# A change to a kernel

A Trainium2 kernel in raw Bass. Each change is traced through the code before it is run; then its result is given, and at the end why.

## The inputs

From the reference program:

~~~python
D_MODEL = 1024
BATCH = 1
SEQ = 512
DEPTH = 2
GRID_W = 64
CTX_LEN = 256
BRANCH_W = D_MODEL // 2
N_BRANCH = 3
M_HEADS = 4
M_DV = BRANCH_W // M_HEADS
M_DQK = M_DV // 2
M_CHUNK = 128
M_INIT = -1e30
POOL_GROUPS = 4
POOL_GC = BRANCH_W // POOL_GROUPS
POOL_WINDOWS = (2, 4, 8, 16)
NA_HEADS = 8
NA_DH = BRANCH_W // NA_HEADS
NA_KH = 8
NA_KW = 16
N_EXPERTS = 16
EXPERT_FF = D_MODEL
EC_FACTOR = 2
ROPE_BASE = 10000.0
RMS_EPS = 1e-6
N_MOD = 6
SPLIT_SIZES = (M_HEADS * M_DQK, M_HEADS * M_DQK, M_HEADS * M_DV, M_HEADS * M_DV, 4 * M_HEADS,
               POOL_GROUPS * POOL_GC, NA_HEADS * NA_DH, NA_HEADS * NA_DH, NA_HEADS * NA_DH,
               N_BRANCH * D_MODEL)
PROJ_W = sum(SPLIT_SIZES)
kernel_name = 'hybrid_mlstm_pool_natten_ecmoe_dit'
_drawn_inputs = setup_inputs
def setup_inputs(seed: int = 0) -> dict:
    key = jax.random.key(seed)
    ks = jax.random.split(key, 20)
    f32 = jnp.float32
    def nrm(k, shape, scale):
        return jax.random.normal(k, shape, f32) * scale
    D = D_MODEL
    lin = jnp.linspace(3.0, 6.0, M_HEADS, dtype=f32)
    gb_base = jnp.zeros((4, M_HEADS), f32).at[1].set(lin).at[3].set(lin)
    return {
        'x': nrm(ks[0], (BATCH, SEQ, D), 1.0),
        'c': nrm(ks[1], (BATCH, D), 1.0),
        'ctx': nrm(ks[2], (BATCH, CTX_LEN, D), 1.0),
        'c_ctx': nrm(ks[3], (D,), 1.0),
        'norm_gain': 1.0 + nrm(ks[4], (DEPTH, 4, D), 0.05),
        'ada_w': nrm(ks[5], (DEPTH, D, N_MOD * D), 0.5 * D ** -0.5),
        'ada_b': nrm(ks[6], (DEPTH, N_MOD * D), 0.02),
        'w_in': nrm(ks[7], (DEPTH, D, PROJ_W), D ** -0.5),
        'mlstm_gate_bias': gb_base[None] + nrm(ks[8], (DEPTH, 4, M_HEADS), 0.1),
        'pool_w': nrm(ks[9], (DEPTH, POOL_GROUPS, POOL_GC, POOL_GC), POOL_GC ** -0.5),
        'pool_scale': 1.0 + nrm(ks[10], (DEPTH, BRANCH_W), 0.1),
        'na_rpb': nrm(ks[11], (DEPTH, NA_HEADS, 2 * NA_KH - 1, 2 * NA_KW - 1), 0.1),
        'w_branch': nrm(ks[12], (DEPTH, N_BRANCH, BRANCH_W, D), BRANCH_W ** -0.5),
        'w_out': nrm(ks[13], (DEPTH, D, D), D ** -0.5),
        'router_w': nrm(ks[14], (DEPTH, D, N_EXPERTS), D ** -0.5),
        'w_gate': nrm(ks[15], (DEPTH, N_EXPERTS, D, EXPERT_FF), D ** -0.5),
        'w_up': nrm(ks[16], (DEPTH, N_EXPERTS, D, EXPERT_FF), D ** -0.5),
        'w_down': nrm(ks[17], (DEPTH, N_EXPERTS, EXPERT_FF, D), EXPERT_FF ** -0.5),
    }
def setup_inputs(seed=0):
    import zlib
    import numpy as np
    out = dict(_drawn_inputs(seed))
    spreads = {}
    factors = {'na_rpb': 3.789}
    for name, (base, spread) in spreads.items():
        noise = np.random.default_rng([zlib.crc32(name.encode()), seed]).standard_normal(out[name].shape)
        drawn = base * np.exp(spread * noise) if base else spread * noise
        out[name] = __import__('jax').numpy.asarray(drawn.astype(out[name].dtype))
    for name, factor in factors.items():
        out[name] = (out[name] * factor).astype(out[name].dtype)
    return out
~~~

## The kernel

This version passes the check below. Parts that the changes do not touch are left out, as marked.

~~~python
import concourse.bass as bass
from concourse import mybir
from contextlib import ExitStack
F32 = mybir.dt.float32
U32 = mybir.dt.uint32
ALU = mybir.AluOpType
ACT = mybir.ActivationFunctionType
AX = mybir.AxisListType
D, S, CTX, DEPTH = 1024, 512, 256, 2
TOK = S + CTX
P = 128
KD = D // P
LT, CT = S // P, CTX // P
NT = LT + CT
BW = D // 2
KB = BW // P
MH, DV, DK = 4, 128, 64
NH, DH = 8, 64
GW, ROWS = 64, 8
# ... lines 20 to 22 left out
NE, FF = 16, 1024
# ... lines 24 to 27 left out
RPW = 64
LCOL, CCOL = 8, 8 + S + 8
CI, CU, CL, CMF, CMB, CNM, CED, CCOS, CSIN = 0, 128, 256, 384, 512, 640, 768, 832, 1088
CW = 1344
def constants():
# ... lines 33 to 51 left out
    half = DK // 2
# ... lines 53 to 62 left out
def build(nc, A, out):
    ctx = ExitStack()
    with ctx:
        def sb(name, width, dt=F32, parts=P):
            return ctx.enter_context(nc.sbuf_tensor(name, [parts, width], dt))
        made = {}
        def sem(name):
            if name not in made:
                made[name] = ctx.enter_context(nc.semaphore(name))
            return made[name]
# ... lines 73 to 75 left out
        x_sb = sb("x_sb", NT * D)[:, :].rearrange("p (t d) -> p t d", t=NT)
        ring_lo = sb("ring_lo", 3 * SLOT)
        ZW = 29000
# ... lines 79 to 85 stand in the diff
            ap = area[0:parts, off:off + width]
            return ap.rearrange(pattern, **k) if pattern else ap
        ident = cst[:, CI:CI + P]
        tri_f, tri_b = cst[:, CU:CU + P], cst[:, CL:CL + P]
        mask_d = [cst[:, CMF:CMF + P], cst[:, CMB:CMB + P]]
        at = [0]
# ... lines 92 to 104 stand in the diff
        ss, rstd, = sm(NT), sm(NT)
        gw = sm(KD * 16, "p (k n) -> p k n", k=KD)
# ... lines 107 to 149 left out
        prT = [cut(zone, o + 512 * i, None, 512) for i in range(2)]; o += 1024
# ... lines 151 to 156 stand in the diff
        pB = cut(zone, o, "p (g t) -> p g t", 4 * PADW, g=4); o += 4 * PADW
# ... lines 158 to 169 left out
        affn = cut(zone, 24600, "p (t e) -> p t e", NT * NE, t=NT)
        affT = cut(zone, 24700, None, TOK, parts=NE)
# ... lines 172 to 190 stand in the diff
        v_dram = [dram(f"v_dram{l}", (S, BW)) for l in range(DEPTH)]
        xn_dram = [dram(f"xn_dram{l}", (TOK, D)) for l in range(DEPTH)]
        moe_dram = [dram(f"moe_dram{l}", (TOK, D)) for l in range(DEPTH)]
        units, filled = {}, [0] * 6
        def add(key, src, slot, pat, **k):
            filled[slot] += 1
            units[key] = (src, slot, filled[slot], pat, k)
        w_in, ada, wbr, wout = A["w_in"], A["ada_w"], A["w_branch"], A["w_out"]
        def kn512(w, c):
            return w[:, c:c + 512].rearrange("(k p) n -> p k n", p=P)
        moe_base = []
        for l in range(DEPTH):
            n = [0]
# ... lines 204 to 214 stand in the diff
                    nxt(("bg", b, j), kn512(w_in[l], C_BG + D * b + 512 * j))
# ... lines 216 to 219 left out
            for s in range(6):
                filled[s] += NE
# ... lines 222 to 230 stand in the diff
            return sem(f"w_ready{s}")
        released = {}
# ... lines 233 to 238 left out
        def TW(l):
            return P * nt(l)
        def streams(l):
# ... lines 242 to 247 stand in the diff
            us = [("L", hg, b, h4) for hg in range(2) for b in range(NB) for h4 in range(4)]
# ... lines 249 to 253 left out
        def _(pe):
            mm, tr = nc.tensor.matmul, nc.tensor.transpose
            def unit(key):
                src, slot, count, _, _ = units[key]
                pe.wait_ge(w_ready(slot), 16 * count)
# ... lines 259 to 264 stand in the diff
                ph = NPH * l
# ... lines 266 to 282 stand in the diff
                        if k == 0:
# ... lines 284 to 298 left out
                            pe.wait_ge(sem("proj_out"), l * PER["proj_out"] + g - 7)
# ... lines 300 to 302 left out
                        i.then_inc(sem("proj"), 1)
                    released[l, name] = ("proj", l * PER["proj"] + g)
                pe.wait_ge(sem("proj_out"), l * PER["proj_out"] + g - 7)
# ... lines 306 to 310 left out
                i.then_inc(sem("proj"), 1)
# ... lines 312 to 338 left out
                for st in range(6):
# ... lines 340 to 345 stand in the diff
                            a_rows(bank(0), r, c).then_inc(sem("m_arow"), 1)
# ... lines 347 to 352 left out
                                pe.wait_ge(sem("m_C"), l * PER["m_C"] + 2 * st + r - 1)
# ... lines 354 to 371 left out
                        if st < 5:
                            pe.wait_ge(sem("m_vw"), l * PER["m_vw"] + 2 * st + r + 1)
                            if 2 * st + r:
                                pe.wait_ge(sem("m_C"), l * PER["m_C"] + 2 * st + r)
                            for h in range(MH):
                                q0 = 64 * (h % 2)
# ... lines 378 to 383 stand in the diff
                    if t >= 2:
# ... lines 385 to 387 left out
                    i.then_inc(sem("oproj"), 1)
# ... lines 389 to 402 left out
                            pe.wait_ge(sem("np_out"), l * PER["np_out"] + g - 3)
# ... lines 404 to 408 left out
                        i.then_inc(sem("np"), 1)
# ... lines 410 to 412 left out
                    pe.wait_ge(sem("np_out"), l * PER["np_out"] + g - 3)
# ... lines 414 to 416 left out
                    i.then_inc(sem("np"), 1)
# ... lines 418 to 420 left out
                def scores(n):
# ... lines 422 to 426 left out
                    sp = bank(n % 2)
# ... lines 428 to 495 left out
                        pe.wait_ge(sem("mg_free"), l * PER["mg_free"] + bi * KD + (f + 1))
# ... lines 497 to 504 left out
                        i.then_inc(sem("mg_mm"), 1)
# ... lines 506 to 538 left out
                for t in range(nt(l)):
                    i = tr(PS[1][0:NE, t * P:(t + 1) * P], affn[:, t, :], ident)
# ... lines 541 to 548 stand in the diff
                    pe.sem_inc(sem("pe_turn"), 1)
                    for k in range(KD):
# ... lines 551 to 585 stand in the diff
        def _(act):
            A_ = nc.scalar.activation
            n_link = [0]
            def link(ins):
# ... lines 590 to 601 stand in the diff
                        link(A_(junk, src[:, t, :], ACT.Square, accum_out=ss[:, t:t + 1]))
                    act.drain()
                    A_(ss[:, 0:tiles], ss[:, 0:tiles], ACT.Sqrt, bias=epsc, scale=1.0 / D).then_inc(sem(f"{tag}_ss{l}"), 1)
                def norm_cols(tag, tiles, dst, which):
                    act.wait_ge(sem(f"{tag}_rstd{l}"), 1)
                    for t in range(0, tiles, 2):
                        A_(xn[:, t, :], x_sb[:, t, :], ACT.Copy, scale=rstd[:, t:t + 1]).then_inc(sem(f"{tag}_xn{l}"), 1)
                    for k in range(KD):
                        act.wait_ge(sem(f"{tag}_T{l}"), k + 1)
                        A_(dst[:, k, 0:S], PS[k % 4][:, 0:S], ACT.Identity, bias=cS[which][:, k, 0:1],
                           scale=cA[which][:, k, 0:1]).then_inc(sem(f"{tag}_colL{l}"), 1)
                if first:
                    act.wait_ge(sem("x_in"), 32)
# ... lines 615 to 620 left out
                        act.wait_ge(sem("proj"), l * PER["proj"] + g + 1)
                        if name == "qk":
                            A_(qk_tm[:, t, 0:256], bank(g % 8)[:, 0:256], ACT.Copy, scale=DK ** -0.5)
                            A_(qk_tm[:, t, 256:512], bank(g % 8)[:, 256:512], ACT.Copy).then_inc(sem("proj_out"), 1)
                        else:
                            A_(v_ext[:, t, :, 0:DV], bank(g % 8).rearrange("p (h n) -> p h n", h=MH), ACT.Copy)\
                                .then_inc(sem("proj_out"), 1)
# ... lines 628 to 642 left out
                for st in range(6):
                    for r in range(2):
                        c = (FW, BWD)[r][st]
                        if c < nt(l):
                            act.wait_ge(sem("m_dm"), l * PER["m_dm"] + u + 1)
                            A_(dmat, dmat, ACT.Exp).then_inc(sem("m_D"), 1)
# ... lines 649 to 654 stand in the diff
                    if t:
                        act.wait_ge(sem("hfin"), l * PER["hfin"] + t)
                    A_(osig, bank(t % 2), ACT.Sigmoid).then_inc(sem("osig"), 1)
                    act.wait_ge(sem("hss"), l * PER["hss"] + t + 1)
                    A_(hss, hss, ACT.Sqrt, bias=epsc, scale=1.0 / DV).then_inc(sem("hroot"), 1)
# ... lines 660 to 665 left out
                    act.wait_ge(sem("np"), l * PER["np"] + g + 1)
                    A_(knT[:, f, :], PS[g % 4][:, 0:TOK], ACT.Copy).then_inc(sem("np_out"), 1)
                    g += 1
                for f in range(KB):
                    act.wait_ge(sem("np"), l * PER["np"] + g + 1)
# ... lines 671 to 674 left out
                        .then_inc(sem("np_out"), 1)
                    g += 1
                for t in range(NT):
                    act.wait_ge(sem("np"), l * PER["np"] + g + 1)
# ... lines 679 to 681 left out
                        A_(vstage[t % 2], PS[g % 4][:, 0:512], ACT.Copy).then_inc(sem("np_out"), 1)
                    else:
                        A_(vctx[:, t - LT, :], PS[g % 4][:, 0:512], ACT.Copy).then_inc(sem("np_out"), 1)
# ... lines 685 to 717 left out
                        act.wait_ge(sem("mg_mm"), l * PER["mg_mm"] + bi * KD + (f + 1))
                        act.wait_ge(sem("mg_free"), l * PER["mg_free"] + bi * KD + (f + 1))
                        A_(sg[f % 2][:, 0:TW(l)], PS[(f % 2) * 2 + 1][:, 0:TW(l)], ACT.Sigmoid).then_inc(sem("mg_sg"), 1)
# ... lines 721 to 727 left out
                for t in range(nt(l)):
# ... lines 729 to 731 left out
                    A_(ss[:, t:t + 1], ss[:, t:t + 1], ACT.Sqrt, bias=epsc, scale=1.0 / D).then_inc(sem("yss"), 1)
# ... lines 733 to 736 left out
                A_(aexp[:, 0:nt(l)], aexp[:, 0:nt(l)], ACT.Exp).then_inc(sem("aexp"), 1)
                phase_end(act, ph + 12)
# ... lines 739 to 756 stand in the diff
                squares("n3", nt(l), xn)
        @block.vector
        def _(dve):
            V = nc.vector
            n_link = [0]
            def link(ins):
# ... lines 763 to 786 stand in the diff
                    dve.wait_ge(sem(f"{tag}_ss{l}"), 1)
                    link(V.reciprocal(rstd[:, 0:tiles], ss[:, 0:tiles]))
                    dve.sem_inc(sem(f"{tag}_rstd{l}"), 1)
# ... lines 790 to 801 left out
                    dve.wait_ge(sem("proj_out"), l * PER["proj_out"] + t + 1)
# ... lines 803 to 815 left out
                dve.wait_ge(sem("proj"), l * PER["proj"] + 13)
# ... lines 817 to 873 left out
                for st in range(6):
                    for r in range(2):
# ... lines 876 to 882 left out
                                .then_inc(sem("m_dm"), 1)
                            dve.wait_ge(sem("m_s"), l * PER["m_s"] + u + 1)
                            dve.wait_ge(sem("m_D"), l * PER["m_D"] + u + 1)
# ... lines 886 to 899 left out
                        if st < 5:
                            dve.wait_ge(sem("m_kv"), l * PER["m_kv"] + 2 * st + r + 1)
                            for q in range(2):
                                V.tensor_tensor(Cdec[64 * q:64 * q + 64], Cst[64 * q:64 * q + 64, r],
                                                xp2[64 * q:64 * q + 64, r, c, q::2].unsqueeze(2).to_broadcast([64, 2, 129]),
                                                ALU.mult)
# ... lines 906 to 911 stand in the diff
                        dve.wait_ge(sem("mtr"), l * PER["mtr"] + t)
                    hs = hsum[:, t, :].rearrange("p (h n) -> p h n", h=MH)
                    link(V.tensor_tensor(htmp, hsum[:, t, :], hsum[:, t, :], ALU.mult))
                    V.tensor_reduce(hss, htmp.rearrange("p (h n) -> p h n", h=MH), AX.X, ALU.add).then_inc(sem("hss"), 1)
# ... lines 916 to 923 left out
                ng = len(us) // 4
                def fin(grp):
                    kind, hg, b, _ = us[grp * 4]
                    dve.wait_ge(sem("a_otr"), l * PER["a_otr"] + grp + 1)
                    src = bank(6)[:, 0:256]
                    if kind == "L":
                        dst = brT[:, 2, 2 * hg:2 * hg + 2, 0:S].rearrange("p f (r b q) -> p f r b q", r=ROWS, b=NB)[:, :, :, b, ::-1]
                        src = src.rearrange("p (f r q) -> p f r q", f=2, r=ROWS)
                    else:
                        dst = brT[:, 2, 2 * hg:2 * hg + 2, S + b * P:S + (b + 1) * P]
                        src = src.rearrange("p (f q) -> p f q", f=2)
# ... lines 935 to 944 left out
                for n, (kind, hg, b, h4) in enumerate(us):
                    dve.wait_ge(sem("a_s"), l * PER["a_s"] + n + 1)
                    sp = bank(n % 2)
# ... lines 948 to 984 left out
                for gi, w in enumerate(WINDOWS):
                    src = (pA, pB)[gi % 2]
# ... lines 987 to 992 left out
                dve.drain().then_inc(sem("mg_free"), 2)
                with dve.Fori(0, 3) as bi:
                    for f in range(KD):
                        dve.wait_ge(sem("mg_sg"), l * PER["mg_sg"] + bi * KD + (f + 1))
                        dve.wait_ge(sem("mg_tfree"), l * PER["mg_tfree"] + bi * KD + (f + 1))
                        V.tensor_tensor(mtmp[f % 2][:, 0:TW(l)], sg[f % 2][:, 0:TW(l)], PS[(f % 2) * 2][:, 0:TW(l)],
                                        ALU.mult).then_inc(sem("mg_free"), 1)
# ... lines 1000 to 1016 left out
                dve.wait_ge(sem("aexp"), l * PER["aexp"] + 1)
# ... lines 1018 to 1023 left out
                for s, t0, cnt in streams(l):
                    rows = affT[:, t0:t0 + cnt]
                    for j in range(cnt // 64):
# ... lines 1027 to 1030 left out
                        if j < cnt // 64 - 1:
                            link(V.match_replace(rows, tv[:, o8:o8 + 8], rows, -1.0))
# ... lines 1033 to 1044 stand in the diff
                    ps = PS[0][:, :].rearrange("p (k c) -> p k c", k=KD)
# ... lines 1046 to 1052 left out
                    i.then_inc(sem("xeT"), 1)
                dve.drain().then_inc(sem("hid"), 1)
                dve.wait_ge(sem("xe_T"), l * PER["xe_T"] + 1)
# ... lines 1056 to 1075 stand in the diff
                link(V.reciprocal(rstd[:, 0:n_t], ss[:, 0:n_t]))
# ... lines 1077 to 1080 left out
                dve.sem_inc(sem(f"x_done{l}"), 1)
        @block.gpsimd
        def _(pool):
            G = nc.gpsimd
            pool.wait_ge(sem("const_in"), 16)
            for l in range(DEPTH):
                ph = NPH * l
                first = l == 0
# ... lines 1089 to 1096 left out
                            pool.wait_ge(sem("m_kv"), l * PER["m_kv"] + 2 * st + r)
                        G.tensor_tensor(vws, v_ext[:, c], xp1[:, r, c, :].unsqueeze(2).to_broadcast([P, MH, 129]), ALU.mult)\
                            .then_inc(sem("m_vw"), 1)
# ... lines 1100 to 1102 left out
                    pool.wait_ge(sem("np_out"), l * PER["np_out"] + 2 * KB + t + 1)
# ... lines 1104 to 1107 left out
                def load_tables(hg):
                    for r in range(ROWS):
                        src = A["rpb"]
                        src = bass.AP(src.tensor, src.offset + (l * NH + hg * 4) * 15 * RPW + (7 - r) * RPW,
# ... lines 1112 to 1144 left out
                pool.drain().then_inc(sem("mg_tfree"), 2)
                with pool.Fori(0, 3) as bi:
                    for f in range(KD):
                        pool.wait_ge(sem("mg_free"), l * PER["mg_free"] + bi * KD + (f + 3))
                        G.tensor_tensor(acc[:, f, 0:TW(l)], acc[:, f, 0:TW(l)], mtmp[f % 2][:, 0:TW(l)], ALU.add)\
                            .then_inc(sem("mg_tfree"), 1)
# ... lines 1151 to 1156 left out
                ns = nslot[l]
# ... lines 1158 to 1161 left out
                                         bass.IndirectOffsetOnAxis(ap=icur[0:ns, 0:1], axis=0)).then_inc(sem("xe_in"), 16)
                gather()
                pool.drain().then_inc(sem("ig_free"), 1)
                pool.wait_ge(sem("icur"), l * PER["icur"] + 1)
                gather()
                with pool.Fori(0, NE) as e:
                    pool.wait_ge(sem("icur"), l * PER["icur"] + e + 2)
                    pool.sem_inc(sem("pool_turn"), 1)
                    gather()
# ... lines 1171 to 1179 stand in the diff
                    .then_inc(sem("moe_in"), 16)
                phase_end(pool, ph + 13)
        @block.sync
        def _(sp):
            last = [None] * 6
            def load(key):
                src, slot, count, _, _ = units[key]
                if last[slot]:
                    sp.wait_ge(sem(last[slot][0]), last[slot][1])
# ... lines 1189 to 1197 stand in the diff
                        (48, 96, A["ada_b"][l].rearrange("(k p) -> k p", p=P)),
# ... lines 1199 to 1207 stand in the diff
                    .then_inc(sem("gw_in"), 16)
                for t in range(NT):
                    sp.dma_start(moe_dram[l][t * P:(t + 1) * P, :], A["zeros"]).then_inc(sem("zero_out"), 16)
# ... lines 1211 to 1222 stand in the diff
                        sp.wait_ge(sem(last[s][0]), last[s][1])
                    elif s == 3:
                        sp.wait_ge(sem("phase"), 4 * (NPH * l + 10))
                    expert_unit(0, s)
# ... lines 1227 to 1234 stand in the diff
            sp.wait_ge(sem(f"x_done{DEPTH - 1}"), 1)
            sp.dma_start(out[0].rearrange("(t p) d -> p t d", p=P), x_sb[:, 0:LT, :]).then_inc(sem("out"), 16)
            sp.wait_ge(sem("out"), 16)
# ... lines 1238 to 1256 left out
~~~

## The check

Each version is built for the chip and then run in the instruction-level simulator with its race detector on. The run must end, and the outputs must be finite and agree with the reference within bounds. A version can fail by a data race, a semaphore race, a deadlock, NaN or inf, wrong values, a read of memory that it has not written, or a refusal by the build. The simulator fills memory that was never written with NaN and refuses most reads of bytes that still belong to an earlier tile.

## Change 1, to the kernel above

~~~diff
--- before.py
+++ after.py
@@ -79,7 +79,7 @@
         zone = sb("zone", ZW)
         cst = sb("cst", CW)
         ones = sb("ones", P)
-        small = sb("small", 2600)
+        small = sb("small", 2960)
         def slot_ap(s):
             return ring_lo[:, s * SLOT:(s + 1) * SLOT] if s < 3 else zone[:, (s - 3) * SLOT:(s - 2) * SLOT]
         def cut(area, off, pattern=None, width=None, parts=P, **k):
@@ -92,13 +92,13 @@
         def sm(width, pattern=None, **k):
             o = at[0]
             at[0] += width
-            assert at[0] <= 2600
+            assert at[0] <= 2960
             return cut(small, o, pattern, width, **k)
         NP_ROWS = 100
         stage = [sm(P) for _ in range(DEPTH)]
         pcol = [sm(NP_ROWS) for _ in range(DEPTH)]
-        csil = sm(16)
-        modc = sm(96, "p (m s) -> p m s", m=48)
+        csil = sm(KD * 32, "p (k m) -> p k m", k=KD)
+        modc = [sm(96, "p (m s) -> p m s", m=48) for _ in range(DEPTH)]
         cA = [sm(16, "p (k s) -> p k s", k=KD) for _ in range(2)]
         cS = [sm(16, "p (k s) -> p k s", k=KD) for _ in range(2)]
         cG = [sm(16, "p (k s) -> p k s", k=KD) for _ in range(2)]
@@ -151,6 +151,7 @@
         o_tm = [cut(zone, o + 256 * i, None, 256) for i in range(2)]; o += 512
         vstage = [cut(zone, o + 512 * i, None, 512) for i in range(2)]; o += 1024
         assert o <= ZW, o
+        modr = cut(zone, 26900, "p (u n) -> p u n", 1536, u=12)
         o = Z0
         pu = cut(zone, o, "p (g t) -> p g t", 4 * PADW, g=4); o += 4 * PADW
         pA = cut(zone, o, "p (g t) -> p g t", 4 * PADW, g=4); o += 4 * PADW
@@ -172,19 +173,22 @@
         tv = cut(zone, 25500, None, 96, parts=NE)
         ti = cut(zone, 25600, None, 96, parts=NE).bitcast(U32)
         tif = cut(zone, 25700, None, 96, parts=NE)
-        gval = cut(zone, 25800, None, NE)
-        gidx = cut(zone, 25820, None, NE + 2).bitcast(U32)
-        icur = cut(zone, 25840, None, 1).bitcast(U32)
-        iprev = cut(zone, 25842, None, 1).bitcast(U32)
-        gcur = cut(zone, 25841, None, 1)
-        aexp = cut(zone, 25850, "p (t e) -> p t e", NT * NE, t=NT)
-        asum, arec = cut(zone, 25950, None, NT), cut(zone, 25960, None, NT)
+        gidx = cut(zone, 25800, None, NE + 2).bitcast(U32)
+        icur = cut(zone, 25820, None, 1).bitcast(U32)
+        twide = cut(zone, 26100, "p (x g n) -> p x g n", 512, parts=NE, x=2, g=2)
+        gval = cut(zone, 25822, "p (g e) -> p g e", 2 * NE, g=2)
+        sidx = cut(zone, 25854, "p (g e) -> p g e", 2 * NE, g=2).bitcast(U32)
+        gcur = cut(zone, 25886, None, 2)
+        iprev = cut(zone, 25888, None, 2).bitcast(U32)
+        aexp = cut(zone, 25900, "p (t e) -> p t e", NT * NE, t=NT)
+        asum, arec = cut(zone, 26000, None, NT), cut(zone, 26010, None, NT)
         xe = cut(zone, 18432, None, 1024)
         xeT = cut(zone, 19456, "p (k c) -> p k c", 768, k=KD)
-        gsil = cut(zone, 20224, None, 384)
-        hid = cut(zone, 20608, "p (f c) -> p f c", 768, f=KD)
-        yfm = cut(zone, 21376, "p (f c) -> p f c", 768, f=KD)
-        ytm = cut(zone, 22144, None, 1024)
+        gsil = cut(zone, 20224, None, 768)
+        hidm = cut(zone, 20992, None, 768)
+        hidL = cut(zone, 21760, "p (b g m) -> p b g m", 512, b=4, g=2)
+        hidC = cut(zone, 22272, "p (b g m) -> p b g m", 256, b=2, g=4)
+        ytm = cut(zone, 22528, None, 768)
         PS = [ctx.enter_context(nc.psum_tensor(f"ps{i}", [P, 1024], F32)) for i in range(4)]
         def bank(j):
             return PS[j // 2][:, (j % 2) * 512:(j % 2) * 512 + 512]
@@ -204,11 +208,15 @@
             def nxt(key, src):
                 add((l,) + key, src, n[0] % 3, None)
                 n[0] += 1
-            for j in range(12):
-                nxt(("ada", j), kn512(ada[l], 512 * j))
+            if l == 0:
+                for j in range(12):
+                    nxt(("ada", 0, j), kn512(ada[0], 512 * j))
             for name, c in (("qk", C_QK), ("v", C_V), ("o", C_O), ("kn", C_KN), ("qn", C_QN), ("vn", C_VN),
                             ("pu", C_PU)):
                 nxt((name,), kn512(w_in[l], c))
+                if name == "v" and l + 1 < DEPTH:
+                    for j in range(12):
+                        nxt(("ada", l + 1, j), kn512(ada[l + 1], 512 * j))
             for b in range(3):
                 nxt(("wb", b), wbr[l, b].rearrange("(k p) n -> p k n", p=P))
                 for j in range(2):
@@ -222,9 +230,9 @@
         PER = dict(hss=6, hroot=6, fabs=1, ga=1, gexp=1, gsum=1, lf=1, logit=1, aff=1, afftr=1, asub=1, aexp=1, top=1,
                    toptr=1, softp=1, moe_in=16, xn_out=16, m_C0=1, pu=1, pw_in=16, arow=12, amax=12,
                    qk_tr=6, qkT=6, m_arow=12, m_s=12, m_qc=12, m_sd=12, m_sdt=12, m_sdT=12, m_num=12, m_h=12,
-                   m_dm=12, m_D=12, m_kv=10, m_vw=10, m_C=10, ada_done=12, mg_mm=24, mg_sg=24, mg_free=26,
-                   mg_tfree=26, unit_done=96, gsil=32, hid=33, icur=17, iprev=16, ig_free=17, xe_T=17, xeT=17, y_T=16,
-                   yfm=32, ytm=17, xe_in=288, y_added=256, proj=13, proj_out=12, np=14, np_out=14, oproj=6,
+                   m_dm=12, m_D=12, m_kv=10, m_vw=10, m_C=10, mg_mm=24, mg_sg=24, mg_free=26,
+                   mg_tfree=26, unit_done=96, gsil=16, hid=17, hid_T=16, hidL=16, icur=17, iprev=16, ig_free=17, xe_T=17, xeT=17, y_T=16,
+                   yfm=32, ytm=17, xe_in=288, y_added=512, proj=13, proj_out=12, np=14, np_out=14, oproj=6,
                    osig=6, hfin=6, mT=6, mtr=6, tab_in=256, a_bm=32, a_s=48, a_exp=48, a_max=48, a_tr=48,
                    a_pT=48, a_pv=48, a_o=12, a_otr=12, a_fin=12, pup=4, pin=4, pmap=4, y=6, yss=6, y_free=8)
         def w_ready(s):
@@ -242,6 +250,7 @@
             return [(0, 0, S)] + ([(1, S, CTX)] if l == 0 else [])
         def both():
             return [(0, 0, S), (1, S, CTX)]
+        SETS = [[(0, 0, 64, 2, 0), (1, 64, 32, 4, 512)], [(0, 0, 64, 2, 0)]]
         nslot = [96, 64]
         FW, BWD = [4, 5, 0, 1, 2, 3], [5, 4, 3, 2, 1, 0]
         def att_units(l):
@@ -259,6 +268,20 @@
                 return slot_ap(slot)
             def k8(w):
                 return w.rearrange("p (k n) -> p k n", k=KD)
+            def ada_unit(l, la, j, b):
+                w = k8(unit((l, "ada", la, j)))
+                for k in range(KD):
+                    for q in range(4):
+                        i = mm(bank(b)[32 * q:32 * q + 32, (j % 4) * P:(j % 4 + 1) * P], csil[:, k, :],
+                               w[:, k, q * P:(q + 1) * P], start=(k == 0 and j % 4 == 0), stop=(k == KD - 1),
+                               skip_group_check=True)
+                i.then_inc(sem("ada_done"), 1)
+                released[l, "ada", la, j] = ("ada_done", 12 * la + j + 1)
+            def ada_columns(la, banks):
+                pe.wait_ge(sem("ada_rows"), 3 * la + 3)
+                for j in range(12):
+                    i = tr(bank(banks[j // 4])[:, (j % 4) * P:(j % 4 + 1) * P], modr[:, j, :], ident)
+                i.then_inc(sem("ada_T"), 1)
             pe.wait_ge(sem("const_in"), 16)
             pe.wait_ge(sem("ones_set"), 1)
             for l in range(DEPTH):
@@ -266,17 +289,15 @@
                 first = l == 0
                 if l:
                     pe.wait_ge(sem(f"growS1_{l - 1}"), 1)
-                pe.wait_ge(sem("stage_in"), 80 * (l + 1))
-                tr(bank(0)[:, 0:NP_ROWS], stage[l][0:NP_ROWS, :], ident[0:NP_ROWS, 0:NP_ROWS]).then_inc(sem("stage_T"), 1)
-                pe.wait_ge(sem("csil"), 1)
-                for j in range(12):
-                    w = k8(unit((l, "ada", j)))
-                    for c in range(4):
-                        for k in range(KD):
-                            i = mm(bank(1)[:, (j * 4 + c) * 2:(j * 4 + c) * 2 + 2], w[:, k, c * P:(c + 1) * P],
-                                   csil[:, k::8], start=(k == 0), stop=(k == KD - 1))
-                    i.then_inc(sem("ada_done"), 1)
-                    released[l, "ada", j] = ("ada_done", l * PER["ada_done"] + j + 1)
+                else:
+                    pe.wait_ge(sem("stage_in"), 80 * DEPTH)
+                    for j in range(DEPTH):
+                        i = tr(bank(0)[:, j * P:j * P + NP_ROWS], stage[j][0:NP_ROWS, :], ident[0:NP_ROWS, 0:NP_ROWS])
+                    i.then_inc(sem("stage_T"), 1)
+                    pe.wait_ge(sem("csil"), 1)
+                    for j in range(12):
+                        ada_unit(0, 0, j, 1 + j // 4)
+                    ada_columns(0, (4, 5, 6))
                 phase_end(pe, ph + 1)
                 def to_columns(tag, tiles):
                     for k in range(KD):
@@ -340,6 +361,11 @@
                     for r in range(2):
                         c = (FW, BWD)[r][st]
                         outp = c < nt(l)
+                        if first:
+                            j = 2 * st + r
+                            if j == 8:
+                                pe.wait_ge(sem("ada_rows"), 4)
+                            ada_unit(0, 1, j, (1, 7, 1)[j // 4])
                         if outp:
                             if u:
                                 pe.wait_ge(sem("m_h"), l * PER["m_h"] + u)
@@ -378,6 +404,8 @@
                                 i = mm(PS[3][q0:q0 + 64, (h // 2) * 129:(h // 2) * 129 + 129],
                                        qk_tm[:, c, 256 + h * 64:256 + h * 64 + 64], vws[:, h, :], start=True, stop=True)
                             i.then_inc(sem("m_kv"), 1)
+                if first:
+                    ada_columns(1, (1, 7, 0))
                 phase_end(pe, ph + 5)
                 w = k8(unit((l, "o")))
                 for t in range(nt(l)):
@@ -541,8 +569,12 @@
                 i.then_inc(sem("afftr"), 1)
                 ns = nslot[l]
                 pe.wait_ge(sem("top"), l * PER["top"] + 1)
-                tr(bank(1)[0:ns, 0:NE], tv[:, 0:ns], ident[0:NE, 0:NE])
-                tr(bank(1)[0:ns, 16:16 + NE], tif[:, 0:ns], ident[0:NE, 0:NE]).then_inc(sem("toptr"), 1)
+                tr(bank(1)[0:ns, 0:NE], tif[:, 0:ns], ident[0:NE, 0:NE])
+                for x in range(2):
+                    for g in range(len(SETS[l])):
+                        c = 16 + (2 * x + g) * NE
+                        i = tr(bank(1)[:, c:c + NE], twide[:, x, g, :], ident[0:NE, 0:NE])
+                i.then_inc(sem("toptr"), 1)
                 phase_end(pe, ph + 12)
                 def gather_T(e, add_):
                     pe.wait_ge(sem("xe_in"), l * PER["xe_in"] + 16 * e + 16 * (1 + add_))
@@ -551,35 +583,40 @@
                         i = tr(PS[0][:, k * 128:k * 128 + ns], xe[0:ns, k * P:(k + 1) * P], ident[0:ns, 0:ns])
                     i.then_inc(sem("xe_T"), 1)
                 gather_T(0, 0)
+                def products(src, s, lhs, banks):
+                    w = slot_ap(s).rearrange("p (k n) -> p k n", k=4)
+                    hk = s % 2
+                    for gi, (_, c0, M, G, _) in enumerate(SETS[l]):
+                        W = D // G
+                        for k in range(4 * hk, 4 * hk + 4):
+                            for j in range(G):
+                                i = mm(bank(banks[gi])[j * M:(j + 1) * M, 0:W], lhs(gi, k), w[:, k % 4, j * W:(j + 1) * W],
+                                       start=(k == 0), stop=(k == KD - 1))
+                    i.then_inc(sem("unit_done"), 1)
                 with pe.Fori(0, NE) as e:
                     pe.wait_ge(sem("xeT"), l * PER["xeT"] + e + 1)
-                    for half in range(2):
-                        for j in range(2):
-                            s = 2 * half + j
-                            pe.wait_ge(w_ready(s), e * 16 + 16 * (moe_base[l][s] + 1))
-                            w = k8(slot_ap(s))
-                            for f in range(4):
-                                for k in range(KD):
-                                    i = mm(bank(2 + s)[:, f * ns:(f + 1) * ns], w[:, k, f * P:(f + 1) * P],
-                                           xeT[:, k, 0:ns], start=(k == 0), stop=(k == KD - 1))
-                            i.then_inc(sem("unit_done"), 1)
+                    for s in range(4):
+                        if s == 2:
+                            pe.wait_ge(sem("ytm"), l * PER["ytm"] + e + 1)
+                            pe.sem_inc(sem("pe_turn"), 1)
+                        pe.wait_ge(w_ready(s), e * 16 + 16 * (moe_base[l][s] + 1))
+                        products(e, s, lambda gi, k: xeT[:, k, SETS[l][gi][1]:SETS[l][gi][1] + SETS[l][gi][2]],
+                                 ((2, 4), (3, 5))[s // 2])
                     gather_T(e, 1)
-                    pe.wait_ge(sem("hid"), l * PER["hid"] + 2 * e + 3)
-                    for half in range(2):
-                        s = 4 + half
+                    pe.wait_ge(sem("hid"), l * PER["hid"] + e + 2)
+                    for b in range(4):
+                        i = tr(bank(6)[:, b * P:(b + 1) * P], hidm[:, b * P:(b + 1) * P], ident)
+                    if first:
+                        for b in range(2):
+                            i = tr(bank(7)[:, b * P:(b + 1) * P], hidm[:, 512 + b * P:512 + (b + 1) * P], ident)
+                    i.then_inc(sem("hid_T"), 1)
+                    pe.wait_ge(sem("hidL"), l * PER["hidL"] + e + 1)
+                    if first:
+                        pe.wait_ge(sem("hidC"), e + 1)
+                    for s in range(4, 6):
                         pe.wait_ge(w_ready(s), e * 16 + 16 * (moe_base[l][s] + 1))
-                        w = k8(slot_ap(s))
-                        for f in range(4):
-                            for k in range(KD):
-                                i = mm(bank(2 + half)[:, f * ns:(f + 1) * ns], w[:, k, f * P:(f + 1) * P],
-                                       hid[:, k, 0:ns], start=(k == 0), stop=(k == KD - 1))
-                        i.then_inc(sem("unit_done"), 1)
-                    pe.wait_ge(sem("yfm"), l * PER["yfm"] + 2 * e + 2)
-                    pe.wait_ge(sem("ytm"), l * PER["ytm"] + e + 1)
-                    pe.sem_inc(sem("pe_turn"), 1)
-                    for k in range(KD):
-                        i = tr(PS[3][0:ns, k * P:(k + 1) * P], yfm[:, k, 0:ns], ident)
-                    i.then_inc(sem("y_T"), 1)
+                        products(e, s, lambda gi, k: hidL[:, k % 4, k // 4, :] if gi == 0 else hidC[:, k % 2, k // 2, :],
+                                 (3, 5))
                 phase_end(pe, ph + 13)
                 gain_rows(1)
         @block.scalar
@@ -590,12 +627,19 @@
                 n_link[0] += 1
                 ins.then_inc(sem("act_link"), 1)
                 act.wait_ge(sem("act_link"), n_link[0])
+            def ada_rows(la, j, b):
+                act.wait_ge(sem("ada_done"), 12 * la + 4 * j + 4)
+                A_(modr[:, 4 * j:4 * j + 4, :], bank(b).rearrange("p (u n) -> p u n", u=4), ACT.Copy)\
+                    .then_inc(sem("ada_rows"), 1)
             for l in range(DEPTH):
                 ph = NPH * l
                 first = l == 0
                 if first:
                     act.wait_ge(sem("pcol"), 1)
-                    A_(csil[:, :], pcol[0][:, 0:16], ACT.Silu).then_inc(sem("csil"), 1)
+                    A_(csil[:, :, 0:2], pcol[0][:, 0:16].rearrange("p (s k) -> p k s", s=2), ACT.Silu)\
+                        .then_inc(sem("csil"), 1)
+                    for j in range(3):
+                        ada_rows(0, j, 1 + j)
                 phase_end(act, ph + 1)
                 def squares(tag, tiles, src):
                     for t in range(tiles):
@@ -649,6 +693,9 @@
                             act.wait_ge(sem("m_sdt"), l * PER["m_sdt"] + u + 1)
                             A_(sdT, bank(0), ACT.Copy).then_inc(sem("m_sdT"), 1)
                             u += 1
+                        if first and (2 * st + r) % 4 == 3:
+                            j = (2 * st + r) // 4
+                            ada_rows(1, j, (1, 7, 1)[j])
                 phase_end(act, ph + 5)
                 for t in range(nt(l)):
                     act.wait_ge(sem("oproj"), l * PER["oproj"] + t + 1)
@@ -739,18 +786,21 @@
                 ns = nslot[l]
                 act.drain().then_inc(sem("ytm"), 1)
                 with act.Fori(0, NE) as e:
-                    for half in range(2):
-                        act.wait_ge(sem("unit_done"), l * PER["unit_done"] + 6 * e + (2 * half + 1))
-                        act.wait_ge(sem("hid"), l * PER["hid"] + 2 * e + (half + 1))
-                        A_(gsil[:, 0:4 * ns], bank(2 + 2 * half)[:, 0:4 * ns], ACT.Silu).then_inc(sem("gsil"), 1)
-                    for half in range(2):
-                        act.wait_ge(sem("unit_done"), l * PER["unit_done"] + 6 * e + (5 + half))
-                        A_(yfm[:, 4 * half:4 * half + 4, 0:ns],
-                           bank(2 + half)[:, 0:4 * ns].rearrange("p (f c) -> p f c", f=4), ACT.Copy)\
-                            .then_inc(sem("yfm"), 1)
-                    act.wait_ge(sem("y_T"), l * PER["y_T"] + e + 1)
+                    act.wait_ge(sem("unit_done"), l * PER["unit_done"] + 6 * e + 2)
+                    act.wait_ge(sem("hid"), l * PER["hid"] + e + 1)
+                    i = A_(gsil[:, 0:512], bank(2), ACT.Silu)
+                    if first:
+                        i = A_(gsil[:, 512:768], bank(4)[:, 0:256], ACT.Silu)
+                    i.then_inc(sem("gsil"), 1)
+                    act.wait_ge(sem("hid_T"), l * PER["hid_T"] + e + 1)
+                    A_(hidL.rearrange("p b g m -> p (b g m)"), bank(6), ACT.Copy).then_inc(sem("hidL"), 1)
+                    act.wait_ge(sem("iprev"), l * PER["iprev"] + e + 1)
                     act.wait_ge(sem("ig_free"), l * PER["ig_free"] + e + 1)
-                    A_(ytm[0:ns, :], PS[3][0:ns, :], ACT.Copy, scale=gcur[0:ns, :]).then_inc(sem("ytm"), 1)
+                    act.wait_ge(sem("unit_done"), l * PER["unit_done"] + 6 * e + 6)
+                    i = A_(ytm[:, 0:512], bank(3), ACT.Copy, scale=gcur[:, 0:1])
+                    if first:
+                        i = A_(ytm[:, 512:768], bank(5)[:, 0:256], ACT.Copy, scale=gcur[:, 1:2])
+                    i.then_inc(sem("ytm"), 1)
                 phase_end(act, ph + 13)
                 put_rows(1)
                 act.wait_ge(sem("moe_in"), l * PER["moe_in"] + 16)
@@ -763,24 +813,33 @@
                 n_link[0] += 1
                 ins.then_inc(sem("dve_link"), 1)
                 dve.wait_ge(sem("dve_link"), n_link[0])
+            def ada_cols(la, banks):
+                dve.wait_ge(sem("ada_T"), la + 1)
+                for j, b in enumerate(banks):
+                    src = bank(b).rearrange("p (u q m) -> p u q m", u=4, q=4)[:, :, :, 0:2]
+                    i = V.tensor_tensor(modc[la][:, 16 * j:16 * j + 16, :].rearrange("p (u q) s -> p u q s", u=4), src,
+                                        pcol[la][:, 48 + 16 * j:64 + 16 * j].rearrange("p (u q) -> p u q", u=4)
+                                        .unsqueeze(3).to_broadcast([P, 4, 4, 2]), ALU.add)
+                link(i)
+            link(V.memset(csil, 0.0))
             V.memset(epsc, EPS)
             V.memset(ones[:, :], 1.0).then_inc(sem("ones_set"), 1)
             dve.wait_ge(sem("const_in"), 16)
             for l in range(DEPTH):
                 ph = NPH * l
                 first = l == 0
-                dve.wait_ge(sem("stage_T"), l + 1)
-                link(V.tensor_copy(pcol[l], bank(0)[:, 0:NP_ROWS]))
-                dve.sem_inc(sem("pcol"), 1)
-                dve.wait_ge(sem("ada_done"), l * PER["ada_done"] + 12)
-                link(V.tensor_tensor(modc, bank(1)[:, 0:96].rearrange("p (m s) -> p m s", s=2),
-                                     pcol[l][:, 48:96].unsqueeze(2).to_broadcast([P, 48, 2]), ALU.add))
+                if first:
+                    dve.wait_ge(sem("stage_T"), 1)
+                    for j in range(DEPTH):
+                        link(V.tensor_copy(pcol[j], bank(0)[:, j * P:j * P + NP_ROWS]))
+                    dve.sem_inc(sem("pcol"), 1)
+                    ada_cols(0, (4, 5, 6))
                 for i, (sh, sc, gt, g_in, g_out) in enumerate(((0, 1, 2, 0, 1), (3, 4, 5, 2, 3))):
                     gcol = pcol[l][:, 16:48].rearrange("p (g k) -> p g k", g=4)
-                    V.tensor_copy(cS[i], modc[:, sh * 8:sh * 8 + 8, :])
-                    link(V.tensor_scalar(cA[i], modc[:, sc * 8:sc * 8 + 8, :], 1.0, None, ALU.add))
+                    V.tensor_copy(cS[i], modc[l][:, sh * 8:sh * 8 + 8, :])
+                    link(V.tensor_scalar(cA[i], modc[l][:, sc * 8:sc * 8 + 8, :], 1.0, None, ALU.add))
                     link(V.tensor_tensor(cA[i], cA[i], gcol[:, g_in, :].unsqueeze(2).to_broadcast([P, 8, 2]), ALU.mult))
-                    V.tensor_tensor(cG[i], modc[:, gt * 8:gt * 8 + 8, :],
+                    V.tensor_tensor(cG[i], modc[l][:, gt * 8:gt * 8 + 8, :],
                                     gcol[:, g_out, :].unsqueeze(2).to_broadcast([P, 8, 2]), ALU.mult)
                 phase_end(dve, ph + 1)
                 def norm_cols(tag, tiles, dst, which):
@@ -906,6 +965,8 @@
                             dve.drain()
                             V.tensor_tensor(Cst[:, r], Cdec, PS[3][:, 0:258].rearrange("p (g n) -> p g n", g=2), ALU.add)\
                                 .then_inc(sem("m_C"), 1)
+                if first:
+                    ada_cols(1, (1, 7, 0))
                 phase_end(dve, ph + 5)
                 for t in range(nt(l)):
                     if t:
@@ -1033,12 +1094,21 @@
                 link(V.tensor_copy(tif[:, 0:nslot[l]], ti[:, 0:nslot[l]]))
                 if first:
                     link(V.tensor_scalar(tif[:, 64:96], tif[:, 64:96], float(S), None, ALU.add))
+                for g, (s, c0, M, G, _) in enumerate(SETS[l]):
+                    wv = twide.rearrange("p x g (j m) -> p x g j m", m=M)
+                    V.tensor_copy(wv[:, 0, g], tv[:, c0:c0 + M].unsqueeze(1).to_broadcast([NE, G, M]))
+                    for j in range(G):
+                        i = V.tensor_scalar(wv[:, 1, g, j], tif[:, c0:c0 + M], float(G), float(j), ALU.mult, ALU.add)
+                link(i)
                 dve.sem_inc(sem("top"), 1)
                 dve.wait_ge(sem("toptr"), l * PER["toptr"] + 1)
                 ns = nslot[l]
-                V.tensor_copy(gval[0:ns, 0:NE], bank(1)[0:ns, 0:NE])
-                V.tensor_copy(gidx[0:ns, 0:NE], bank(1)[0:ns, 16:16 + NE])
-                link(V.tensor_copy(gidx[0:ns, NE:NE + 2], bank(1)[0:ns, 16:18]))
+                V.tensor_copy(gidx[0:ns, 0:NE], bank(1)[0:ns, 0:NE])
+                V.tensor_copy(gidx[0:ns, NE:NE + 2], bank(1)[0:ns, 0:2])
+                for g in range(len(SETS[l])):
+                    V.tensor_copy(gval[:, g, :], bank(1)[:, 16 + g * NE:16 + (g + 1) * NE])
+                    i = V.tensor_copy(sidx[:, g, :], bank(1)[:, 48 + g * NE:48 + (g + 1) * NE])
+                link(i)
                 link(V.tensor_copy(icur[0:ns, :], gidx[0:ns, 0:1]))
                 phase_end(dve, ph + 12)
                 def modulate(tag_e):
@@ -1056,20 +1126,23 @@
                 V.tensor_copy(icur[0:ns, :], gidx[0:ns, 1:2]).then_inc(sem("icur"), 1)
                 modulate(0)
                 with dve.Fori(0, NE) as e:
-                    V.tensor_copy(gcur[0:ns, :], gval[0:ns, bass.ds(e, 1)])
                     dve.wait_ge(sem("ig_free"), l * PER["ig_free"] + e + 1)
-                    V.tensor_copy(iprev[0:ns, :], gidx[0:ns, bass.ds(e, 1)]).then_inc(sem("iprev"), 1)
-                    for half in range(2):
-                        dve.wait_ge(sem("unit_done"), l * PER["unit_done"] + 6 * e + (2 * half + 2))
-                        dve.wait_ge(sem("gsil"), l * PER["gsil"] + 2 * e + (half + 1))
-                        V.tensor_tensor(hid[:, 4 * half:4 * half + 4, 0:ns],
-                                        gsil[:, 0:4 * ns].rearrange("p (f c) -> p f c", f=4),
-                                        bank(3 + 2 * half)[:, 0:4 * ns].rearrange("p (f c) -> p f c", f=4), ALU.mult)\
-                            .then_inc(sem("hid"), 1)
+                    ng = len(SETS[l])
+                    V.tensor_copy(gcur[:, 0:ng], gval[:, 0:ng, bass.ds(e, 1)].rearrange("p g o -> p (g o)"))
+                    V.tensor_copy(iprev[:, 0:ng], sidx[:, 0:ng, bass.ds(e, 1)].rearrange("p g o -> p (g o)"))\
+                        .then_inc(sem("iprev"), 1)
+                    dve.wait_ge(sem("unit_done"), l * PER["unit_done"] + 6 * e + 4)
+                    dve.wait_ge(sem("gsil"), l * PER["gsil"] + e + 1)
+                    i = V.tensor_tensor(hidm[:, 0:512], gsil[:, 0:512], bank(3), ALU.mult)
+                    if first:
+                        i = V.tensor_tensor(hidm[:, 512:768], gsil[:, 512:768], bank(5)[:, 0:256], ALU.mult)
+                    i.then_inc(sem("hid"), 1)
+                    if first:
+                        dve.wait_ge(sem("hid_T"), e + 1)
+                        V.tensor_copy(hidC.rearrange("p b g m -> p (b g m)"), bank(7)[:, 0:256]).then_inc(sem("hidC"), 1)
                     dve.wait_ge(sem("xe_T"), l * PER["xe_T"] + e + 2)
                     V.tensor_copy(icur[0:ns, :], gidx[0:ns, bass.ds(e + 2, 1)]).then_inc(sem("icur"), 1)
                     modulate(e)
-                    dve.wait_ge(sem("ytm"), l * PER["ytm"] + e + 2)
                 phase_end(dve, ph + 13)
                 dve.wait_ge(sem(f"growS1_{l}"), 1)
                 dve.wait_ge(sem(f"n3_ss{l}"), 1)
@@ -1171,9 +1244,13 @@
                     pool.wait_ge(sem("iprev"), l * PER["iprev"] + e + 1)
                     pool.wait_ge(sem("ytm"), l * PER["ytm"] + e + 2)
                     pool.sem_inc(sem("pool_turn"), 1)
-                    G.indirect_dma_start(moe_dram[l][0:TW(l), :], bass.IndirectOffsetOnAxis(ap=iprev[0:ns, 0:1], axis=0),
-                                         ytm[0:ns, :], None, compute_op=ALU.add).then_inc(sem("y_added"), 16)
-                    pool.wait_ge(sem("y_added"), l * PER["y_added"] + 16 * e + 16)
+                    nset = len(SETS[l])
+                    for g, (_, _, M, parts, c) in enumerate(SETS[l]):
+                        W = D // parts
+                        G.indirect_dma_start(moe_dram[l][0:TW(l), :].rearrange("t (j n) -> (t j) n", n=W),
+                                             bass.IndirectOffsetOnAxis(ap=iprev[:, g:g + 1], axis=0),
+                                             ytm[:, c:c + W], None, compute_op=ALU.add).then_inc(sem("y_added"), 16)
+                    pool.wait_ge(sem("y_added"), l * PER["y_added"] + 16 * nset * e + 16 * nset)
                     pool.sem_inc(sem("ig_free"), 1)
                 pool.wait_ge(sem("xe_in"), (l + 1) * PER["xe_in"])
                 pool.dma_start(xn[:, 0:nt(l), :], moe_dram[l][0:TW(l), :].rearrange("(t p) d -> p t d", p=P))\
@@ -1189,9 +1266,8 @@
                 nk = src.shape[1]
                 sp.dma_start(slot_ap(slot).rearrange("p (k n) -> p k n", k=nk), src).then_inc(w_ready(slot), 16)
                 last[slot] = released[key]
+            sp.dma_start(cst[:, :], A["tables"]).then_inc(sem("const_in"), 16)
             for l in range(DEPTH):
-                if l == 0:
-                    sp.dma_start(cst[:, :], A["tables"]).then_inc(sem("const_in"), 16)
                 rows = ((0, 8, A["c"][0].rearrange("(k p) -> k p", p=P)),
                         (8, 16, A["c_ctx"].rearrange("(k p) -> k p", p=P)),
                         (16, 48, A["norm_gain"][l].rearrange("g (k p) -> (g k) p", p=P)),
@@ -1199,9 +1275,9 @@
                         (96, 100, A["pool_scale"][l].rearrange("(k p) -> k p", p=P)))
                 for r0, r1, src in rows:
                     sp.dma_start(stage[l][r0:r1, :], src).then_inc(sem("stage_in"), 16)
-                if l == 0:
-                    sp.dma_start(x_sb[:, 0:LT, :], A["x"][0].rearrange("(t p) d -> p t d", p=P)).then_inc(sem("x_in"), 16)
-                    sp.dma_start(x_sb[:, LT:NT, :], A["ctx"][0].rearrange("(t p) d -> p t d", p=P)).then_inc(sem("x_in"), 16)
+            sp.dma_start(x_sb[:, 0:LT, :], A["x"][0].rearrange("(t p) d -> p t d", p=P)).then_inc(sem("x_in"), 16)
+            sp.dma_start(x_sb[:, LT:NT, :], A["ctx"][0].rearrange("(t p) d -> p t d", p=P)).then_inc(sem("x_in"), 16)
+            for l in range(DEPTH):
                 sp.dma_start(gw, w_in[l][:, C_G:C_G + 16].rearrange("(k p) n -> p k n", p=P)).then_inc(sem("gw_in"), 16)
                 sp.dma_start(rw, A["router_w"][l].rearrange("(k p) n -> p k n", p=P)).then_inc(sem("gw_in"), 16)
                 sp.dma_start(gbias, A["mlstm_gate_bias"][l].rearrange("(o g) h -> o (g h)", o=1).to_broadcast([P, 16]))\
@@ -1211,12 +1287,12 @@
                 for key in units:
                     if key[0] == l:
                         load(key)
-                exp_src = [(A["w_gate"], 0), (A["w_up"], 0), (A["w_gate"], 512), (A["w_up"], 512),
+                exp_src = [(A["w_gate"], 0), (A["w_gate"], 512), (A["w_up"], 0), (A["w_up"], 512),
                            (A["w_down"], 0), (A["w_down"], 512)]
                 def expert_unit(e, s):
                     w, c = exp_src[s]
-                    sp.dma_start(slot_ap(s).rearrange("p (k n) -> p k n", k=KD),
-                                 w[l][bass.ds(e, 1), :, c:c + 512].rearrange("o (k p) n -> p (o k) n", p=P))\
+                    sp.dma_start(slot_ap(s).rearrange("p (k n) -> p k n", k=4),
+                                 w[l][bass.ds(e, 1), c:c + 512, :].rearrange("o (k p) n -> p (o k) n", p=P))\
                         .then_inc(w_ready(s), 16)
                 for s in range(6):
                     if s < 3:
@@ -1227,8 +1303,10 @@
                 with sp.Fori(1, NE) as e:
                     for s in range(6):
                         sp.wait_ge(sem("unit_done"), l * PER["unit_done"] + 6 * e + (s - 5))
+                        sp.sem_inc(sem("sp_turn"), 1)
                         s2, back = (s - 2) % 6, 1 if s < 2 else 0
                         sp.wait_ge(w_ready(s2), 16 * e + 16 * (moe_base[l][s2] + 1 - back))
+                        sp.sem_inc(sem("sp_turn"), 1)
                         expert_unit(e, s)
                 for s in range(6):
                     last[s] = ("unit_done", l * PER["unit_done"] + 6 * NE - 5 + s)
~~~

### Trace

1. Hunks in order.
- `small` 2600 to 2960. `csil` becomes [P,8,32]; `modc` becomes two tiles.
- `modr` at zone 26900, width 1536.
- Top-k index tiles re-laid; `twide`, `sidx`, `hidm`, `hidL`, `hidC` added; `ytm` is now 768 wide.
- Unit order: layer 1's ada weights load after layer 0's "v". `PER` counts and `SETS` change.
- PE: `ada_unit` and `ada_columns` in the prologue (banks 1-6) and in the mLSTM loop (banks 1, 7, 0). MoE `products` on banks 2-5, transposes on 6 and 7.
- ACT: `ada_rows`, `gsil`, `hidL`, `ytm`. DVE: `ada_cols`, `twide`, `gcur`/`iprev`, `hidm`, `hidC`.
- Pool: one scatter-add per set. SP: all stage loads first, expert halves split by rows, `sp_turn`.

2. Space. `csil` grows 240 words and `modc` 96, so 336 in all against 360 more. `modr` ends at 28436, below 29000. Index tiles: `gidx` 25800-25818, `icur` 25820, `gval` 25822-25854, `sidx` 25854-25886, `gcur` to 25888, `iprev` to 25890, `aexp` 25900-25996, `asum` 26000, `arec` 26010-26016, `twide` 26100-26612. MoE: `gsil` 20224-20992, `hidm` to 21760, `hidL` to 22272, `hidC` to 22528, `ytm` to 23296, below `affn` at 24600. No overlap among the tiles listed here. The mLSTM tiles that might share 26900-28436 are left out.

3. Does `ada_unit` accumulate correctly in a shared bank? The output is `bank(b)[32 * q:32 * q + 32, ...]`, one quadrant per q. `start=(k == 0 and j % 4 == 0)` clears bank × quadrant once for each q. At j%4 = 1 to 3, k=0 finds clear bits in new columns and overwrites, then adds. The Trainium skill's PSUM page gives exactly this idiom: first_mm on the first matmul there only, with disjoint columns. Rows 2-31 of each quadrant come from `V.memset(csil, 0.0)`, so all 128 rows that ACT copies are written.

4. Is `csil` written before use? The memset is linked, then `pcol` is incremented after both `pcol` copies; ACT waits `pcol` 1, writes columns 0:2 and increments `csil`; PE waits it. Closed. `stage_in` is awaited at 80*2=160, the total of ten DMAs.

5. Column mapping. `modr[32q+m, j, n]` holds channel 512j+128q+n. Its transpose puts column 32q+m in block j%4. `ada_cols` reads "p (u q m)" with m 0:2 into modc row 16J+4u+q = 4j+q, and adds pcol 48+16J onward. Correct, with one PSUM input per instruction.

6. Ada interleaving, layer 0. PE iteration i=2*st+r issues unit j=i into bank 1 (0-3), 7 (4-7), 1 (8-11). ACT copies at i=3, 7, 11 after `ada_done` 16, 20, 24. PE at j=8 waits `ada_rows` 4, which is three prologue copies plus the first one here, made at ACT's iteration 3. No cycle follows. `ada_columns(1, ...)` waits `ada_rows` 6, so banks 1 and 7 are read by then. Bank 0 was last read by ACT's `A_(sdT, bank(0), ACT.Copy)`. The banks of m_s, m_qc and m_num are in left-out lines, so a collision there is neither shown nor excluded.

7. Weights ring. The keys (0,"ada",0,j) and (0,"ada",1,j) match between `nxt`, `unit` and `released`. SP loads qk, v, twelve ada, o; PE uses that order. `ada_done` release values 12*la+j+1 run 1-24. No deadlock.

8. Layer 1 start: the removed waits on `stage_T` and `ada_done` leave DVE writing `cS`, `cA`, `cG` at once. Could a reader remain? The gain rows of layer 0 feed `growS1_0`, and DVE waits `growS1_{l}` at the end of layer 0. The norm reads lie before earlier `phase_end`s. `modc[1]` was linked in layer 0. Closed.

9. Top-k tiles. `twide` is filled over G*M = 2*64 = 128 and 4*32 = 128 columns. The transposes land at columns 16+16g (gates) and 48+16g (indices) of bank 1; DVE reads those same columns. Index = token*G+j, with +512 already added to slots 64:96. In layer 1 neither writer nor reader touches g=1.

10. Products. Set 0: M=64, G=2, W=512; set 1: M=32, G=4, W=256. Outputs start at partitions 0/64 and 0/32/64/96, legal column tiles, each within one bank. `start=(k == 0)` is per quadrant group: s even covers k 0-3, s odd k 4-7. The groups are in different quadrants, which the same PSUM page calls independent. Slots 0,1 hold gate rows, 2,3 up, 4,5 down, matching `exp_src`. Hidden block k = 4j+b is read as `hidL[:, k % 4, k // 4]`; context k = 2j+b as `hidC[:, k % 2, k // 2]`. Correct.

11. MoE loop, e=0. PE gate: `unit_done` 2; ACT waits that and `hid` 1 (the drain), giving `gsil` 1. Up waits `ytm` 1 (the drain); `unit_done` 4; DVE multiplies, `hid` 2. PE transposes, `hid_T` 1; ACT gives `hidL` 1, DVE `hidC` 1; down gives `unit_done` 6. DVE passed `ig_free` 1 and gave `iprev` 1. ACT writes `ytm`, count 2; Pool scatters, `ig_free` 2. At e=7 the values are 44, 8, 8, 46, 9, 8, 48, 9. At e=15, `unit_done` reaches 96, `hid` 17, `ytm` 17, `ig_free` 17, agreeing with `PER`.

12. Reuse in the loop.
- Banks 2,4: PE at e+1 follows `hid` e+2, after `gsil` was read.
- Banks 3,5: up waits `ytm` e+1; down waits `hid` e+2.
- `xeT`: DVE rewrites it after `unit_done` 6e+4.
- `hidm`: rewritten after 6(e+1)+4, past the transposes.
- `hidL`, `hidC`: rewritten after the next `hid_T`; matmuls complete in program order.

13. DVE lost its wait `ytm` e+2. Can it overwrite `gcur` early? The copy now stands after `ig_free` e+1, which Pool raises after `y_added` and `ytm` of trip e-1. ACT waits `iprev` e+1 before reading. `ytm` itself is guarded by ACT's `ig_free` wait. Closed.

14. Two scatter-adds are in flight in layer 0 on one semaphore. The wait is 16*2*e+32, the full sum, so neither can stand in for the other; the total 512 equals `PER`. Do they touch the same bytes? Set 0 rows are 2*token+j for token below 512, in 512-wide rows; set 1 rows are 4*(token+512)+j in 256-wide rows. The DRAM ranges are disjoint at word 524288. The Trainium skill's warning about accumulates applies to the same bytes only. Whether the detector takes an indirect destination as the whole tensor is not shown; this stays the largest doubt.

15. `rearrange("p g o -> p (g o)")` and "o (k p) n -> p (o k) n" merge a dimension of size 1 across unequal steps. The address set is plain; the second pattern already stands in the version before the change, and how the builder treats the first is not shown.

16. Weighing. No printed line gives a certain fault. The riskiest access is the pair of scatter-adds, closed by the disjoint indices and by `pool.wait_ge(sem("y_added"), l * PER["y_added"] + 16 * nset * e + 16 * nset)`. Next come banks 1 and 7 and `modr` during the mLSTM, whose neighbours are left out. The forecast is a pass, with a data race as the likeliest failure.

Verdict before the run: it passes the check (chance of passing: 66 in 100).

### Result

The version passed the check.

## Why change 1 passed

A near version failed with a data race:

~~~text
PsumBankConflict: PSUM bank conflict (core 0): PE WRITE(ps1) and the earlier Activation READ(ps1) both use PSUM bank 3, partitions 0-31, and nothing orders them: the earlier instruction is Activation instruction #290 and engine PE is only synchronized with Activation instructions through #289.
Prior Instruction I-5778 : ACT Activation wait:S[unit_done]>=R[Activation_tmp_5775] out=[dt.float32@zone_set+22528:[[29000, 128], [1, 512]]] in=[dt.float32@ps1_set+512:[[1024, 128], [1, 512]], 0, dt.float32@zone_set+25886:[[29000, 128], [1, 1]], 0] func=ActivationFunctionType.Copy 
[cut]
~~~

From that version to this one:

~~~diff
--- before.py
+++ after.py
@@ -597,9 +597,11 @@
                     pe.wait_ge(sem("xeT"), l * PER["xeT"] + e + 1)
                     for s in range(4):
+                        if s == 2:
+                            pe.wait_ge(sem("ytm"), l * PER["ytm"] + e + 1)
+                            pe.sem_inc(sem("pe_turn"), 1)
                         pe.wait_ge(w_ready(s), e * 16 + 16 * (moe_base[l][s] + 1))
                         products(e, s, lambda gi, k: xeT[:, k, SETS[l][gi][1]:SETS[l][gi][1] + SETS[l][gi][2]],
                                  ((2, 4), (3, 5))[s // 2])
                     gather_T(e, 1)
-                    pe.wait_ge(sem("ytm"), l * PER["ytm"] + e + 1)
                     pe.wait_ge(sem("hid"), l * PER["hid"] + e + 2)
                     for b in range(4):
~~~

The place where the near version broke is bank 3, which `products` uses twice per expert: the up half (s = 2, 3) and the down half (s = 4, 5). ACT empties the down result with `A_(ytm[:, 0:512], bank(3), ACT.Copy, scale=gcur[:, 0:1])`, and layer 0 does the same for bank 5. The next expert's up matmuls must therefore wait for that copy.

Here `pe.wait_ge(sem("ytm"), l * PER["ytm"] + e + 1)` stands under `if s == 2`, before the first write to banks 3 and 5. ACT's `drain` gives `ytm` 1, and trip e's copies give e + 2, so trip e + 1 waits for exactly the previous copies.

In the near version that wait stood after `gather_T(e, 1)`, behind the s = 2 and 3 matmuls. The message names the result: a PE write to ps1, bank 3, against ACT's Copy from ps1+512 to zone+22528 (`ytm`) with the scale at zone+25886 (`gcur`). PE is synchronized with ACT only through ACT's instruction #289, one before that read, #290. The rule, that different engines touching one bank and quadrant need an order, is in the message and on the Trainium skill's PSUM page.

The trace in hindsight. The forecast was right. Step 12 decided it, in the line "Banks 3,5: up waits `ytm` e+1"; step 11 traced the same semaphore, from the drain's 1, which the first up product waits for, to its final count of 17.



Step 16 ranked the pair of scatter-adds as riskiest, while the near version broke at bank 3. The pass settles for the checker the doubts of steps 14 and 15 and, in step 6, the unseen neighbours of banks 1, 7 and 0; steps 2 and 6 said that they met left-out lines. What the chip does is not run.

To carry over. When a loop reuses a PSUM bank for two products per trip, check that the wait for the last evacuation stands before the first matmul of the next trip into that bank, not merely before the second product.
